# A change to a kernel

A Trainium2 kernel in raw Bass. Each change is traced through the code before it is run; then its result is given, and at the end why.

## The inputs

From the reference program:

~~~python
D_MODEL = 1024
BATCH = 1
SEQ = 256
DEPTH = 1
SSM_EXPAND = 2
D_INNER = SSM_EXPAND * D_MODEL
SSM_HEAD_DIM = 64
SSM_HEADS = D_INNER // SSM_HEAD_DIM
SSM_GROUPS = 4
SSM_STATE = 128
SSM_CONV = 4
SSM_CHUNK = 128
D_CONV = D_INNER + 2 * SSM_GROUPS * SSM_STATE
ATT_HEADS = 16
ATT_HEAD_DIM = 64
ATT_KV_GROUPS = 4
ATT_HPG = ATT_HEADS // ATT_KV_GROUPS
ATT_WIDTH = ATT_HEADS * ATT_HEAD_DIM
KV_WIDTH = ATT_KV_GROUPS * ATT_HEAD_DIM
CMP_BLOCK = 32
CMP_STRIDE = 16
CMP_HIDDEN = 256
SLC_BLOCK = 64
SLC_TOPK = 16
WINDOW = 512
ATT_Q_BLOCK = 64
FORCE_BONUS = 1000.0
N_BRANCH = 2
EPS = 1e-6
NEG_INF = -1e30
IN_SIZES = (D_INNER, D_CONV, SSM_HEADS, ATT_WIDTH, 6 * KV_WIDTH, 3 * ATT_HEADS, ATT_WIDTH, N_BRANCH * D_MODEL)
IN_SPLITS = tuple(int(v) for v in np.cumsum(IN_SIZES)[:-1])
IN_TOTAL = int(sum(IN_SIZES))
kernel_name = 'hybrid_ssd_nsa_griffin_block'
_drawn_inputs = setup_inputs
def setup_inputs(seed: int = 0) -> dict:
    key = jax.random.key(seed)
    ks = jax.random.split(key, 24)
    nl = DEPTH
    def nrm(k, shape, sd):
        return jax.random.normal(k, shape, jnp.float32) * sd
    dt0 = jnp.exp(jax.random.uniform(ks[9], (nl, SSM_HEADS), jnp.float32, math.log(1e-3), math.log(1e-1)))
    fan_cmp = CMP_BLOCK * ATT_HEAD_DIM
    return {
        'x': nrm(ks[0], (BATCH, SEQ, D_MODEL), 1.0),
        'c': nrm(ks[1], (BATCH, D_MODEL), 1.0),
        'w_ada': nrm(ks[2], (nl, D_MODEL, 3 * D_MODEL), 0.5 * D_MODEL ** -0.5),
        'b_ada': nrm(ks[3], (nl, 3 * D_MODEL), 0.01),
        'g_pre': 1.0 + nrm(ks[4], (nl, D_MODEL), 0.05),
        'g_post': 1.0 + nrm(ks[5], (nl, D_MODEL), 0.05),
        'w_in': nrm(ks[6], (nl, D_MODEL, IN_TOTAL), D_MODEL ** -0.5),
        'conv_w': nrm(ks[7], (nl, SSM_CONV, D_CONV), SSM_CONV ** -0.5),
        'conv_b': nrm(ks[8], (nl, D_CONV), 0.01),
        'dt_bias': dt0 + jnp.log(-jnp.expm1(-dt0)),
        'a_log': jnp.log(jax.random.uniform(ks[10], (nl, SSM_HEADS), jnp.float32, 1.0, 16.0)),
        'd_skip': 1.0 + nrm(ks[11], (nl, SSM_HEADS), 0.1),
        'g_ssm_norm': 1.0 + nrm(ks[12], (nl, D_INNER), 0.05),
        'w_ssm_out': nrm(ks[13], (nl, D_INNER, D_MODEL), D_INNER ** -0.5),
        'cmp_pos_k': nrm(ks[14], (nl, CMP_BLOCK, ATT_HEAD_DIM), 0.1),
        'cmp_w1_k': nrm(ks[15], (nl, fan_cmp, CMP_HIDDEN), fan_cmp ** -0.5),
        'cmp_w2_k': nrm(ks[16], (nl, CMP_HIDDEN, ATT_HEAD_DIM), CMP_HIDDEN ** -0.5),
        'cmp_pos_v': nrm(ks[17], (nl, CMP_BLOCK, ATT_HEAD_DIM), 0.1),
        'cmp_w1_v': nrm(ks[18], (nl, fan_cmp, CMP_HIDDEN), fan_cmp ** -0.5),
        'cmp_w2_v': nrm(ks[19], (nl, CMP_HIDDEN, ATT_HEAD_DIM), CMP_HIDDEN ** -0.5),
        'w_nsa_out': nrm(ks[20], (nl, ATT_WIDTH, D_MODEL), ATT_WIDTH ** -0.5),
        'w_out': nrm(ks[21], (nl, D_MODEL, D_MODEL), D_MODEL ** -0.5),
    }
def setup_inputs(seed=0):
    import zlib
    import numpy as np
    out = dict(_drawn_inputs(seed))
    spreads = {}
    factors = {'b_ada': 4.38,
     'conv_b': 8.0,
     'd_skip': 2.923,
     'g_ssm_norm': 2.891,
     'cmp_pos_k': 64.0,
     'cmp_pos_v': 6.157,
     'cmp_w1_k': 5.192,
     'cmp_w2_k': 5.071}
    for name, (base, spread) in spreads.items():
        noise = np.random.default_rng([zlib.crc32(name.encode()), seed]).standard_normal(out[name].shape)
        drawn = base * np.exp(spread * noise) if base else spread * noise
        out[name] = jnp.asarray(drawn.astype(out[name].dtype))
    for name, factor in factors.items():
        out[name] = (out[name] * factor).astype(out[name].dtype)
    return out
~~~

## The kernel

This version passes the check below. Parts that the changes do not touch are left out, as marked.

~~~python
import math
import numpy as np
import concourse.bass as bass
from concourse import mybir
P = 128
SEQ, D_MODEL = 256, 1024
D_INNER, SSM_HEADS, HEAD_DIM, SSM_GROUPS, STATE, CHUNK = 2048, 32, 64, 4, 128, 128
ATT_HEADS, KV_GROUPS, HPG = 16, 4, 4
CMP_BLOCK, CMP_STRIDE, CMP_HIDDEN = 32, 16, 256
N_CMP = (SEQ - CMP_BLOCK) // CMP_STRIDE + 1
EPS = 1e-6
NEG = -1e30
KT = D_MODEL // P
NCHUNK = SEQ // CHUNK
HPC = SSM_HEADS // SSM_GROUPS
QUADS = SSM_HEADS // 4
TPG = 4
D_CONV = D_INNER + 2 * SSM_GROUPS * STATE
OFF_Z = 0
OFF_X = D_INNER
OFF_B = OFF_X + D_INNER
OFF_C = OFF_B + SSM_GROUPS * STATE
OFF_DT = OFF_X + D_CONV
OFF_Q = OFF_DT + SSM_HEADS
OFF_KV = OFF_Q + ATT_HEADS * HEAD_DIM
OFF_GATE = OFF_KV + 6 * KV_GROUPS * HEAD_DIM
OFF_ZA = OFF_GATE + 3 * ATT_HEADS
OFF_MG = OFF_ZA + ATT_HEADS * HEAD_DIM
GATE_ROW = 64
def weight_units():
    units = [("dtg", 0, 0)]
# ... lines 32 to 38 left out
    units += [("q", j, 0) for j in range(8)]
    for n, kind in enumerate(("ks", "kw", "vs", "vw")):
        for j in range(2):
            units += [(kind, j, 0)] + ([("ag", 0, 2 + 2 * n + j)] if n < 3 else [])
# ... lines 43 to 46 left out
UNITS = weight_units()
NATIVE = ("w1k", "w1v", "ag")
CONV = ("b", "c", "x")
LAST_PART = {"w1k": 3, "w1v": 3, "ssm": 1, "ag": 8}
def schedule():
    after = {}
    def put(u, *steps):
        after.setdefault(u, []).extend(steps)
# ... lines 55 to 78 left out
    at = UNITS.index
# ... lines 80 to 84 left out
    put(at(("vw", 1, 0)) + 2, ("vt", 1))
    put(at(("q", 0, 0)) + 1, ("zero", 0))
    put(at(("ag", 0, 7)) + 1, ("agR", 0))
    put(at(("ag", 0, 7)) + 2, ("agT", 0))
    put(at(("q", 7, 0)) + 2, ("cs", 0))
    put(at(("q", 7, 0)) + 4, ("cs2", 0))
    put(at(("q", 7, 0)) + 6, ("ct", 0))
    put(at(("q", 7, 0)) + 7, ("ct", 1))
    t0 = at(("kw", 1, 0)) + 2
# ... lines 94 to 98 left out
    last_h = at(("mg", 15, 0))
    for p in range(ATT_HEADS // 2):
        put(t0 + 8 + 4 * p, ("pv", p))
        put(max(last_h + 3, t0 + 9 + 4 * p), ("osp", p))
# ... lines 103 to 115 left out
STEPS, LATE_STEPS = schedule()
SPLIT_IDX, NATIVE_IDX, TILE_IDX = {}, {}, {}
# ... lines 118 to 124 left out
SPLIT_UNITS = sorted(SPLIT_IDX)
T_STEPS = ("dtT", "acs", "bt", "cb", "xt", "ea", "st", "ssq", "hidT", "kcp", "vcp", "vt", "cs", "ct", "pt", "agT")
T_IDX, S_IDX, Y_IDX, HAPPENS = {}, {}, {}, {}
# ... lines 128 to 148 left out
    elif _kind in ("z", "za", "w1k", "w1v"):
        TH_IDX[(_kind, _j)] = len(TH_IDX)
PAR = {}
def _par(name, n):
    PAR[name] = (PAR["end"][1] if "end" in PAR else 0, (PAR["end"][1] if "end" in PAR else 0) + n)
    PAR["end"] = (0, PAR[name][1])
# ... lines 155 to 158 left out
CST = {}
def _cst(name, n):
    CST[name] = (CST["end"][1] if "end" in CST else 0, (CST["end"][1] if "end" in CST else 0) + n)
    CST["end"] = (0, CST[name][1])
# ... lines 163 to 165 left out
G_BANKS = 3
RAW_SLOTS, HI_SLOTS, LO_SLOTS = 4, 4, 4
FINAL_DVE = 6
AHEAD = LO_SLOTS - 1
def lo_share(n):
    return 7 if UNITS[SPLIT_UNITS[n]][0] in ("x", "z") else 6
def build(nc, xT, par_in, cst_in, alibi_q, alibi_k, w_ada1, wpack, out):
    f32, f32r, bf16 = mybir.dt.float32, mybir.dt.float32r, mybir.dt.bfloat16
    ALU, ACT, AX = mybir.AluOpType, mybir.ActivationFunctionType, mybir.AxisListType
    cursor = [(nc.sbuf_base + 63) // 64 * 64]
    def place(name, shape, dt, at=None):
        size = (int(np.prod(shape[1:])) * (2 if dt == bf16 else 4) + 63) // 64 * 64
        off = cursor[0] if at is None else at
        if at is None:
            cursor[0] += size
        return nc.alloc_sbuf_tensor_at(name, shape, dt, offset=off)
    h_at = cursor[0]
    HH = place("h_hi", [P, KT, SEQ], f32r)
    HL = place("h_lo", [P, KT, SEQ], f32r)
    RAW = place("w_raw", [P, RAW_SLOTS, 1024], f32)
    WH = place("w_hi", [P, HI_SLOTS, 1024], f32r)
    WL = place("w_lo", [P, LO_SLOTS, 1024], f32r)
    PR = place("params", [P, PAR["end"][1]], f32)
    CS = place("consts", [P, CST["end"][1]], f32)
    IDB = place("ident_bf16", [P, P], bf16)
    MSL = place("mask_sl_bf16", [P, P], bf16)
    MQK = place("mask_qk_bf16", [P, P], bf16)
    CW = place("conv_half", [P, 120], f32)
    MOD = place("mod", [P, 16], f32)
    AB = place("ada_scale", [P, 16], f32)
    GG = place("gate_times_g", [P, 2, 8], f32)
    GATE = place("att_gate", [P, 2, ATT_HEADS, 3], f32)
    SM = place("softmax_small", [P, 2, 4, 4], f32)
    ys_at = cursor[0]
    F0 = place("dt_gate_T", [P, SEQ], f32)
    DTT = place("dt_gate_tok", [P, 2, P], f32)
    DT = place("dt", [P, 2, SSM_HEADS], f32)
    DTW = place("dt_work", [P, 6, 2, SSM_HEADS], f32)
    ADT4 = place("adt4", [P, 2, 4, SSM_HEADS], f32)
    HI4 = place("acs_hi", [P, 2, P], f32r)
    TP = place("acs_rows", [P, 2, P], f32)
    ST = place("acs_cols", [P, 2, P], f32r)
    ONZ = place("ones_then_zeros", [P, P], f32r)
    DS = place("decay_to_end", [P, SSM_HEADS], f32)
    AEX = place("exp_a_log", [P, SSM_HEADS], f32)
    HI4X = place("released", [1, 1], f32)
    assert cursor[0] - ys_at >= 8192, cursor[0] - ys_at
    YS = place("y_ssm_out", [P, 8, SEQ], f32, at=ys_at)
    z_at = cursor[0]
    Z = place("z_gate_then_y", [P, 16, SEQ], f32)
    YNH = place("ynorm_hi", [P, 16, SEQ], f32r, at=z_at)
    YNL = place("ynorm_lo", [P, 16, SEQ], f32r)
    ZA = place("z_att_then_o", [P, 8, SEQ], f32)
    q_at = cursor[0]
    QS = place("q_hi_lo", [P, ATT_HEADS, SEQ], f32r)
    KH = place("k_hi", [P, KV_GROUPS, 2, SEQ], f32r)
    KL = place("k_lo", [P, KV_GROUPS, 2, SEQ], f32r)
    V = place("v", [P, 2, 2, KV_GROUPS, HEAD_DIM], f32)
    over_at = cursor[0]
    kb = 1024
    assert over_at + 48 * kb <= 229344, over_at
    ADA = place("w_ada_shift_scale", [P, KT, 2048], f32, at=z_at)
    XT = place("x_T", [P, KT, SEQ], f32, at=over_at)
    SQX = place("x_sq", [P, KT, SEQ], f32, at=over_at + 8 * kb)
    RX = place("rstd_x", [P, 2, SEQ], f32, at=over_at + 16 * kb)
    ROWS = place("ada_rows", [P, 512], f32, at=over_at + 18 * kb)
    XG = place("x_conv_T", [P, 2, TPG, SEQ], f32, at=q_at)
    BTT = place("b_T", [P, 4, SEQ], f32, at=q_at + 8 * kb)
    CTT = place("c_T", [P, 4, SEQ], f32, at=q_at + 12 * kb)
    BTOK = place("b_tok", [P, 4, STATE], f32, at=q_at + 16 * kb)
    XDT = place("x_dt", [P, 2, HPC, HEAD_DIM], f32, at=q_at + 18 * kb)
    XDS = place("x_dt_decay", [P, HPC, HEAD_DIM], f32, at=q_at + 22 * kb)
    STA = place("state", [P, HPC * HEAD_DIM], f32, at=q_at + 24 * kb)
    CB = place("cb_T", [P, 4, 2, P], f32, at=q_at + 26 * kb)
    MV = place("seg_moving", [P, 2, 4, P], f32r, at=over_at)
    EX = place("decay", [P, 2, 4, P], f32, at=over_at + 4 * kb)
    MM = place("cb_decay", [P, 2, 4, P], f32, at=over_at + 8 * kb)
    EA = place("exp_acs", [P, 4, P], f32, at=over_at + 12 * kb)
    CE = place("c_exp_acs", [P, 4, P], f32, at=over_at + 14 * kb)
    SQ = place("y_sq", [P, 4, SEQ], f32, at=over_at + 16 * kb)
    YT = place("y_tmp", [P, 2, SEQ], f32, at=over_at + 20 * kb)
    RN = place("rstd_y", [P, 2, SEQ], f32, at=over_at + 22 * kb)
    BLK = place("cmp_blocks", [P, 2, 16, KV_GROUPS * N_CMP], f32, at=over_at + 24 * kb)
    KVC = place("kv_cmp_T", [P, 4, SEQ], f32, at=over_at + 32 * kb)
    HID = place("cmp_hidden", [P, 2, CMP_HIDDEN], f32, at=over_at + 36 * kb)
    HVR = place("hid_v_T", [P, 2, KV_GROUPS, 4, 32], f32, at=over_at + 38 * kb)
    ACC = place("conv_acc", [P, 2, SEQ], f32, at=over_at + 42 * kb)
    TH = place("tanh_tmp", [P, 2, SEQ], f32, at=over_at + 44 * kb)
    HIDK = place("hid_k_T", [P, 2, 60], f32, at=over_at + 46 * kb)
    KCH = place("k_cmp_hi", [P, KV_GROUPS, 16], f32r, at=over_at + 46 * kb + 512)
    KCL = place("k_cmp_lo", [P, KV_GROUPS, 16], f32r, at=over_at + 46 * kb + 768)
    MT = place("merge_tanh", [P, 16, SEQ], f32, at=over_at)
    CSW = place("cmp_scores", [P, 2, ATT_HEADS, 16], f32, at=ys_at + 4 * kb)
    CSM = place("cmp_small", [P, 3, 2, ATT_HEADS], f32, at=ys_at + 6 * kb)
    E = place("probs", [P, 2, 2, 384], f32, at=over_at + 16 * kb)
    PT = place("probs_T", [P, 2, 2, 384], f32, at=over_at + 22 * kb)
    PC = place("cmp_probs", [P, 2, ATT_HEADS, 32], f32, at=ys_at)
    PCT = place("cmp_probs_T", [P, KV_GROUPS, SEQ], f32, at=over_at + 28 * kb)
    VC = place("v_cmp", [P, KV_GROUPS, 2, P], f32, at=over_at + 32 * kb)
    ALQ = place("alibi_q", [P, ATT_HEADS * SEQ], bf16, at=over_at + 36 * kb)
    ALK = place("alibi_k", [P, 2, SEQ], bf16, at=over_at + 47 * kb)
    VT = place("v_T", [P, 2, SEQ], f32, at=over_at + 44 * kb)
    OH = place("o_hi", [P, 8, SEQ], f32r, at=h_at)
    OL = place("o_lo", [P, 8, SEQ], f32r, at=h_at + 8 * kb)
    MH = place("merged_hi", [P, 8, SEQ], f32r, at=z_at)
    ML = place("merged_lo", [P, 8, SEQ], f32r, at=z_at + 8 * kb)
    MTMP = place("merge_tmp", [P, 2, 2, SEQ], f32, at=over_at + 16 * kb)
    SQO = place("out_sq", [P, 2, SEQ], f32, at=over_at + 20 * kb)
    ROWS2 = place("ada_gate_rows", [P, 256], f32, at=ys_at + 6 * kb + 512)
    RF = place("rstd_out", [P, 2, SEQ], f32, at=over_at + 24 * kb)
    XR = place("x_residual", [P, 8, SEQ], f32, at=over_at + 28 * kb)
    OUT = place("out_T", [P, 8, SEQ], f32, at=q_at - 8 * kb)
    def par(name, lo=0, hi=None):
        a, b = PAR[name]
        return PR[:, a + lo:(b if hi is None else a + hi)]
    def cst(name, lo=0, hi=None):
        a, b = CST[name]
        return CS[:, a + lo:(b if hi is None else a + hi)]
    GB = [nc.alloc_psum_tensor(f"gemm{i}", [P, 512], f32) for i in range(G_BANKS)]
    SB = [nc.alloc_psum_tensor(f"score{i}", [P, 512], f32) for i in range(2)]
    TB = [nc.alloc_psum_tensor(f"small{i}", [P, 512], f32) for i in range(2)]
    YB = nc.alloc_psum_tensor("y_or_o", [P, 512], f32)
    sems = {}
    def sem(name):
        if name not in sems:
            sems[name] = nc.alloc_semaphore(name)
        return sems[name]
# ... lines 293 to 301 left out
    consts_made, zeros = sem("consts_made"), sem("zeros")
# ... lines 303 to 311 left out
    kch_done, kh_done, qh_done, cs_sub, cs_exp, pc_done, max_done, p_done, oh_done, o_split = map(
        sem, ("kch", "kh", "qh", "cs_sub", "cs_exp", "pc", "max", "p", "oh", "o_split"))
    rows2_done, gg_done, mf_done, mh_done, ml_done, osq_full, varf_done, rf_done = map(
        sem, ("rows2", "gg", "mf", "mh", "ml", "osq_full", "varf", "rf"))
    fin_done = [sem("fin_vector"), sem("fin_gpsimd")]
    dve_seq, act_seq, pool_seq = sem("dve_seq"), sem("act_seq"), sem("pool_seq")
    def conv_index(kind, j):
        return {"b": j, "c": 4 + j, "x": 8 + j}[kind]
    def conv_src(kind, j):
        return {"x": j, "b": 16 + j, "c": 20 + j}[kind]
    def conv_dst(kind, j):
        return {"b": BTT, "c": CTT}[kind][:, j, :] if kind != "x" else XG[:, (j // TPG) % 2, j % TPG, :]
    def wait_small_full(eng, key):
        eng.wait_ge(t_full[T_IDX[key] % 2], T_IDX[key] // 2 + 1)
    def wait_small_out(eng, key):
        eng.wait_ge(t_free[T_IDX[key] % 2], T_IDX[key] // 2 + 1)
    def wait_tile_full(eng, tile):
        u = UNITS.index(tile + (LAST_PART.get(tile[0], 0),))
        if u in SPLIT_IDX:
            eng.wait_ge(unit_mm, SPLIT_IDX[u] + 1)
        else:
            eng.wait_ge(native_mm, NATIVE_IDX[u] + 1)
    out_count = {}
    for tile in TILE_IDX:
# ... lines 336 to 338 left out
    def wait_tile_out(eng, tile):
        if tile in out_count:
            eng.wait_ge(g_free[TILE_IDX[tile] % G_BANKS], out_count[tile])
        else:
            eng.wait_ge(gated, TH_IDX[tile] + 1)
    def wait_y_full(eng, key):
        eng.wait_ge(y_full, Y_IDX[key] + 1)
    def wait_y_out(eng, key):
        eng.wait_ge(y_free, Y_IDX[key] + 1)
    def finished_tile(u):
        kind, j, part = UNITS[u]
        return (kind, j) if part == LAST_PART.get(kind, 0) else None
    def compress_blocks(eng, e, b):
        wait_tile_out(eng, ("vc" if b else "kc", 0))
        wait_tile_out(eng, ("vc" if b else "kc", 1))
        pos = PAR["pos_v" if b else "pos_k"][0]
        for g in range(KV_GROUPS):
            rows = slice(64 * (g % 2), 64 * (g % 2) + 64)
            kv = KVC[rows, 2 * b + g // 2, :].rearrange("p (j r n) -> p n r j", r=8, n=2)
            for n in range(2):
                for half in range(2):
                    r = PR[rows, pos + 16 * half + n:pos + 16 * half + 16:2].unsqueeze(2).to_broadcast([64, 8, N_CMP])
                    e.tensor_tensor(BLK[64 * n:64 * n + 64, b, 8 * half:8 * half + 8, N_CMP * g:N_CMP * (g + 1)],
                                    kv[:, n, :, half:half + N_CMP], r, ALU.add).then_inc(blk_done[b], 1)
                    if b:
                        eng.wait_ge(blk_done[b], 4 * g + 2 * n + half + 1)
    with nc.Block() as block:
        @block.sync
        def _(sp):
# ... lines 368 to 370 left out
            for k in range(KT):
# ... lines 372 to 374 left out
                if k == KT - 2:
                    sp.dma_start(RAW[:, 0, :], wpack[0]).then_inc(w_in[0], 16)
            sp.dma_start(RAW[:, 1, :], wpack[1]).then_inc(w_in[1], 16)
            sp.dma_start(CS[:, early:CST["end"][1]], cst_in[:, early:CST["end"][1]]).then_inc(cst2_in_s, 16)
            for u in range(2, len(UNITS)):
                if u >= RAW_SLOTS:
                    v = u - RAW_SLOTS
                    if v in SPLIT_IDX:
                        sp.wait_ge(lo_ready, SPLIT_IDX[v] + 1)
                        sp.wait_ge(lo_rest_ready, SPLIT_IDX[v] + 1)
                    else:
                        sp.wait_ge(native_mm, NATIVE_IDX[v] + 1)
                sp.dma_start(RAW[:, u % RAW_SLOTS, :], wpack[u]).then_inc(w_in[u % RAW_SLOTS], 16)
                if u == UNITS.index(("ks", 0, 0)):
                    wait_small_full(sp, ("vcp", 0, 0))
                    sp.wait_ge(zeros, 8)
                    sp.dma_start(ALQ[0:6].bitcast(mybir.dt.uint16), alibi_q).then_inc(al_in, 16)
                    sp.dma_start(ALK[0:6].bitcast(mybir.dt.uint16), alibi_k).then_inc(al2_in, 16)
                if u == UNITS.index(("out", 0, 0)):
                    wait_y_out(sp, ("pv", 7))
                    sp.dma_start(XR[:], xT).then_inc(xr_in, 16)
            for m, (who, value) in ((6, (1, 1)), (0, (0, 1)), (2, (0, 2)), (4, (0, 3))):
                sp.wait_ge(fin_done[who], value)
                sp.dma_start(out[:, m:m + 2, :], OUT[:, m:m + 2, :]).then_inc(out_done, 16)
            sp.wait_ge(out_done, 4 * 16)
        @block.tensor
        def _(pe):
# ... lines 402 to 415 left out
            pe.wait_ge(zeros, 1)
# ... lines 417 to 419 left out
            def begin_small(key):
                n = T_IDX[key]
                if n >= 2:
                    pe.wait_ge(t_free[n % 2], n // 2)
                return TB[n % 2]
            def end_small(ins, key):
                ins.then_inc(t_full[T_IDX[key] % 2], 1)
# ... lines 427 to 483 left out
            for step in STEPS:
# ... lines 485 to 610 left out
                elif what == "vt":
                    key = step + (0,)
                    bank = begin_small(key)
                    wait_tile_out(pe, ("vw" if i else "vs", 0))
                    wait_tile_out(pe, ("vw" if i else "vs", 1))
                    for kt in range(2):
                        for j in range(2):
# ... lines 618 to 620 left out
                elif what == "cs":
# ... lines 622 to 625 left out
                    pe.wait_ge(zeros, 5)
                    wait_small_out(pe, ("kcp", 0, 0))
                    for qt in range(2):
                        for h in range(ATT_HEADS):
                            o = 256 * qt + 16 * h
                            q = QS[:, h, P * qt:P * qt + P]
                            nc.tensor.matmul(bank[:, o:o + 16], q, KCH[:, h // HPG, :], start=True, stop=False)
                            last = nc.tensor.matmul(bank[:, o:o + 16], q, KCL[:, h // HPG, :], start=False, stop=True)
# ... lines 634 to 647 left out
                        for tile in (("ks", 0), ("ks", 1), ("kw", 0), ("kw", 1)):
# ... lines 649 to 710 left out
        def _(act):
            def split_hi(n):
                u = SPLIT_UNITS[n]
                act.wait_ge(w_in[u % RAW_SLOTS], 16 * (u // RAW_SLOTS + 1))
                if n >= HI_SLOTS:
                    act.wait_ge(unit_mm, n - HI_SLOTS + 1)
                nc.scalar.copy(WH[:, n % HI_SLOTS, :], RAW[:, u % RAW_SLOTS, :]).then_inc(hi_ready, 1)
            def tanh_half(tile, src, rows=P):
                k = TH_IDX[tile]
                if k >= 2:
                    act.wait_ge(gated, k - 1)
                nc.scalar.activation(TH[0:rows, k % 2, :], src, ACT.Tanh, scale=0.5).then_inc(th_full, 1)
            pending = []
            def read_out(tile):
                if tile is None:
                    return
                kind, j = tile
                t = TILE_IDX[tile]
                bank = GB[t % G_BANKS][:, 0:SEQ]
                wait_tile_full(act, tile)
                if kind in CONV:
                    ci, col = conv_index(kind, j), conv_src(kind, j)
                    if ci >= 2:
                        act.wait_ge(gated, max(v for k, v in TH_IDX.items() if k[0] in CONV and conv_index(*k) == ci - 2) + 1)
                    nc.scalar.activation(ACC[:, ci % 2, :], bank, ACT.Identity, bias=CW[:, 96 + col:97 + col],
                                         scale=CW[:, 4 * col + 3:4 * col + 4]).then_inc(conv_acc, 1)
                if pending:
                    prev = pending.pop()
                    ci = conv_index(*prev)
                    wait_tile_out(act, prev)
                    k = TH_IDX[prev]
                    if k >= 2:
                        act.wait_ge(gated, k - 1)
                    nc.scalar.activation(TH[:, k % 2, :], ACC[:, ci % 2, :], ACT.Tanh).then_inc(th_full, 1)
                if kind in CONV:
                    pending.append(tile)
                elif kind == "dtg":
                    nc.scalar.activation(F0[:], bank, ACT.Identity, bias=par("dt_bias")).then_inc(g_free[t % G_BANKS], 1)
                elif kind in ("z", "za"):
                    tanh_half(tile, bank)
                elif kind in NATIVE:
                    tanh_half(tile, GB[t % G_BANKS][0:60, 0:CMP_HIDDEN], 60)
                elif kind in ("kc", "vc"):
                    nc.scalar.copy(KVC[:, j + 2 * (kind == "vc"), :], bank).then_inc(g_free[t % G_BANKS], 1)
                elif kind in ("vs", "vw"):
                    if kind == "vw":
                        wait_small_full(act, ("vt", 0, 0))
                    else:
                        wait_tile_out(act, ("w1v", 0))
                    nc.scalar.copy(VT[:, j, :], bank).then_inc(g_free[t % G_BANKS], 1)
                elif kind in ("ks", "kw"):
                    for half in range(2):
                        for dup in range(2):
                            nc.scalar.copy(KH[64 * dup:64 * dup + 64, 2 * j + half, int(kind == "kw"), :],
                                           GB[t % G_BANKS][64 * half:64 * half + 64, 0:SEQ]).then_inc(kh_done, 1)
                elif kind == "q":
                    for half in range(2):
                        nc.scalar.mul(QS[0:64, 2 * j + half, :], GB[t % G_BANKS][64 * half:64 * half + 64, 0:SEQ],
                                      HEAD_DIM ** -0.5).then_inc(qh_done, 1)
                elif kind == "mg":
                    nc.scalar.activation(MT[:, j, :], bank, ACT.Tanh, scale=0.5).then_inc(g_free[t % G_BANKS], 1)
                elif kind == "nsa":
                    act.wait_ge(mf_done, j + 1)
                    nc.scalar.copy(MH[:, j, :], MTMP[:, j % 2, 1, :]).then_inc(mh_done, 1)
                elif kind == "out":
                    act.wait_ge(gg_done, 1)
                    nc.scalar.mul(OUT[:, j, :], bank, GG[:, 1, j:j + 1])
                    if j >= 2:
                        act.wait_ge(osq_full, j - 1)
                    nc.scalar.activation(SQO[:, j % 2, :], bank, ACT.Square).then_inc(g_free[t % G_BANKS], 1)
# ... lines 781 to 787 left out
            act.wait_ge(zeros, 1)
            act.wait_ge(ada_full, 1)
            for j in range(4):
                nc.scalar.copy(ROWS[32 * j:32 * j + 1, :], SB[0][32 * j:32 * j + 1, :]).then_inc(rows_done, 1)
            for k in range(KT):
                act.wait_ge(h_f32, k + 1)
                nc.scalar.copy(HH[:, k, :], XT[:, k, :]).then_inc(h_hi, 1)
            for n in range(1, AHEAD):
                split_hi(n)
            act.wait_ge(cw_ready, 1)
            done = None
            for step in LATE_STEPS:
# ... lines 800 to 803 left out
                if what == "gemm":
                    if i + AHEAD in SPLIT_IDX:
                        split_hi(SPLIT_IDX[i + AHEAD])
                    read_out(done)
                    done = finished_tile(i)
                elif what == "flush":
                    read_out(done)
                elif what == "dtT":
                    wait_small_full(act, key)
                    nc.scalar.copy(DTT[:], bank[:, 0:2 * P].rearrange("p (c f) -> p c f", c=2)).then_inc(release, 1)
                    wait_small_out(act, key)
                    nc.scalar.activation(GATE[:], DTT[:, :, GATE_ROW:GATE_ROW + 48].rearrange("p c (h n) -> p c h n", n=3),
# ... lines 816 to 860 left out
                elif what == "ynhi":
                    act.wait_ge(ynf_done, i + 1)
                    nc.scalar.copy(YNH[:, i, :], YT[:, i % 2, :]).then_inc(ynh_done, 1)
                elif what == "hidT":
                    wait_small_full(act, key)
                    if i == 0:
                        nc.scalar.mul(HIDK[:].rearrange("p k n -> p (k n)"), bank[:, 0:120], 0.5).then_inc(release, 1)
                    else:
                        act.wait_ge(zeros, 2)
                        for k in range(2):
                            src = bank[:, 60 * k:60 * k + 60].rearrange("p (g j) -> p g j", g=KV_GROUPS).unsqueeze(2)
                            last = nc.scalar.mul(HVR[:, k, :, :, 0:N_CMP], src.to_broadcast([P, KV_GROUPS, 4, N_CMP]), 0.5)
                        last.then_inc(release, 1)
                elif what == "kcp":
                    wait_small_full(act, key)
                    act.wait_ge(zeros, 5)
                    nc.scalar.copy(KCH[:, :, 0:N_CMP], bank[:, 0:60].rearrange("p (g j) -> p g j", g=KV_GROUPS)).then_inc(kch_done, 1)
                elif what == "vcp":
                    wait_small_full(act, key)
                    act.wait_ge(zeros, 3)
                    for hh in range(4):
                        rows = slice(32 * hh, 32 * hh + 32)
                        last = nc.scalar.copy(VC[rows, :, hh // 2, 64 * (hh % 2):64 * (hh % 2) + 64],
                                              bank[rows, 0:256].rearrange("p (g d) -> p g d", g=KV_GROUPS))
                    last.then_inc(release, 1)
                elif what == "vt":
                    wait_small_full(act, key)
                    nc.scalar.copy(V[:, i, :, :, :].rearrange("p k g d -> p (k g d)"), bank[:, :]).then_inc(release, 1)
                elif what == "cs":
                    act.wait_ge(cs_sub, 1)
                    nc.scalar.activation(CSW[:], CSW[:], ACT.Exp).then_inc(cs_exp, 1)
                elif what == "ct":
                    wait_small_full(act, key)
                    nc.scalar.copy(PCT[:, 2 * i:2 * i + 2, :].rearrange("p g q -> p (g q)"), bank[:, :]).then_inc(release, 1)
                elif what == "ex":
                    n, k = S_IDX[("sc", i)], i % 2
                    if i >= 2:
                        wait_small_full(act, ("pt", i - 2, 1))
                    for qt in range(2):
                        act.wait_ge(max_done, 2 * i + qt + 1)
                        nk = P * (qt + 1)
                        for b in range(2):
                            c = 2 * qt + b
                            last = nc.scalar.activation(E[:, k, b, P * qt:P * qt + nk], SB[qt][:, nk * b:nk * b + nk], ACT.Exp,
                                                        bias=SM[:, k, 0, c:c + 1], accum_out=SM[:, k, 1, c:c + 1])
                        last.then_inc(s_free[qt], 1)
                elif what == "pt":
                    wait_small_full(act, key)
                    if i >= 2:
                        wait_y_full(act, ("pv", i // 2 - 1))
                    nc.scalar.copy(PT[:, i % 2, :, 0:SEQ], bank[:, :].rearrange("p (b q) -> p b q", b=2)).then_inc(release, 1)
                elif what == "osp":
                    wait_y_out(act, ("pv", i))
                    nc.scalar.copy(OH[:, i, :], ZA[:, i, :]).then_inc(oh_done, 1)
                elif what == "agR":
                    act.wait_ge(zeros, 7)
                    act.wait_ge(native_mm, NATIVE_IDX[UNITS.index(("ag", 0, KT - 1))] + 1)
                    for j in range(4):
                        nc.scalar.copy(ROWS2[32 * j:32 * j + 1, :], YB[32 * j:32 * j + 1, 0:256]).then_inc(rows2_done, 1)
            act.wait_ge(varf_done, 1)
            nc.scalar.activation(RF[:, 0, :], RF[:, 0, :], ACT.Sqrt).then_inc(rf_done, 1)
        @block.vector
        def _(dve):
            count = [0]
            def link(ins):
                count[0] += 1
                ins.then_inc(dve_seq, 1)
                dve.wait_ge(dve_seq, count[0])
            def split_lo(n):
                u = SPLIT_UNITS[n]
                dve.wait_ge(hi_ready, n + 1)
                if n >= LO_SLOTS:
                    dve.wait_ge(unit_mm, n - LO_SLOTS + 1)
                c = P * lo_share(n)
                nc.vector.tensor_tensor(WL[:, n % LO_SLOTS, 0:c], RAW[:, u % RAW_SLOTS, 0:c], WH[:, n % HI_SLOTS, 0:c],
                                        ALU.subtract).then_inc(lo_ready, 1)
            def gate(tile, out_ap, src, rows=P):
                k = TH_IDX[tile]
                dve.wait_ge(th_full, k + 1)
                if tile[0] in CONV:
                    wait_tile_out(dve, tile)
                nc.vector.scalar_tensor_tensor(out_ap, TH[0:rows, k % 2, :], 1.0, src, ALU.add, ALU.mult).then_inc(gated, 1)
# ... lines 943 to 973 left out
                    gate(tile, HID[0:60, int(kind == "w1v"), :], GB[t % G_BANKS][0:60, 0:CMP_HIDDEN], 60)
# ... lines 975 to 1024 left out
            dve.wait_ge(h_hi, KT)
            nc.vector.tensor_tensor(HL[:, KT - 1, :], XT[:, KT - 1, :], HH[:, KT - 1, :], ALU.subtract).then_inc(h_ready, 1)
            for n in range(1, AHEAD):
                split_lo(n)
            done = None
            for step in LATE_STEPS:
# ... lines 1031 to 1034 left out
                if what == "gemm":
                    if i + AHEAD in SPLIT_IDX:
                        split_lo(SPLIT_IDX[i + AHEAD])
                    read_out(done)
                    done = finished_tile(i)
                elif what == "flush":
                    read_out(done)
                elif what == "acs":
# ... lines 1043 to 1046 left out
                    nc.vector.tensor_copy(TP[0:32], HI4[0:32]).then_inc(cols_ready, 1)
                    nc.vector.tensor_tensor(TP[32:64], acs[32:64], HI4[32:64], ALU.subtract).then_inc(cols_ready, 1)
                    nc.vector.tensor_copy(ST[64:96], HI4[64:96]).then_inc(cols_ready, 1)
                    nc.vector.tensor_tensor(ST[96:128], acs[96:128], HI4[96:128], ALU.subtract).then_inc(cols_ready, 1)
# ... lines 1051 to 1091 left out
                elif what == "ynlo":
                    dve.wait_ge(ynh_done, i + 1)
                    nc.vector.tensor_tensor(YNL[:, i, :], YT[:, i % 2, :], YNH[:, i, :], ALU.subtract).then_inc(yn_done, 1)
                elif what == "blk" and i == 0:
                    compress_blocks(dve, nc.vector, 0)
                elif what == "kcp":
                    dve.wait_ge(kch_done, 1)
                    nc.vector.tensor_tensor(KCL[:, :, 0:N_CMP], bank[:, 0:60].rearrange("p (g j) -> p g j", g=KV_GROUPS),
                                            KCH[:, :, 0:N_CMP], ALU.subtract).then_inc(release, 1)
                elif what == "cs":
                    wait_small_full(dve, key)
                    dve.wait_ge(cst2_in_s, 16)
                    sc = bank[:, :].rearrange("p (t h j) -> p t h j", t=2, h=ATT_HEADS)
                    nc.vector.tensor_tensor(CSW[:], sc, cst("bias_c").rearrange("p (t h j) -> p t h j", t=2, h=ATT_HEADS),
                                            ALU.add).then_inc(release, 1)
                    wait_small_out(dve, key)
                    link(nc.vector.tensor_reduce(CSM[:, 0], CSW[:], AX.X, ALU.max))
                    nc.vector.tensor_tensor(CSW[:], CSW[:], CSM[:, 0].unsqueeze(3).to_broadcast([P, 2, ATT_HEADS, 16]),
                                            ALU.subtract).then_inc(cs_sub, 1)
                elif what == "cs2":
                    dve.wait_ge(cs_exp, 1)
                    dve.wait_ge(zeros, 6)
# ... lines 1114 to 1168 left out
            for m in range(0, FINAL_DVE, 2):
                r = RF[:, 1, :].unsqueeze(1).to_broadcast([P, 2, SEQ])
                link(nc.vector.tensor_tensor(OUT[:, m:m + 2, :], OUT[:, m:m + 2, :], r, ALU.mult))
                nc.vector.tensor_tensor(OUT[:, m:m + 2, :], OUT[:, m:m + 2, :], XR[:, m:m + 2, :], ALU.add).then_inc(fin_done[0], 1)
        @block.gpsimd
        def _(pool):
            made = [0]
            def link(ins):
                made[0] += 1
                ins.then_inc(pool_seq, 1)
                pool.wait_ge(pool_seq, made[0])
            nc.gpsimd.memset(ROWS[:], 0.0).then_inc(zeros, 1)
            pool.wait_ge(zeros, 1)
            for n, (ap, value) in enumerate(((ST[0:64].bitcast(f32), 1.0), (TP[64:128], -1.0), (ONZ[0:64].bitcast(f32), 1.0),
# ... lines 1183 to 1186 left out
            pool.wait_ge(cst2_in_s, 16)
            nc.gpsimd.tensor_copy(IDB[:], cst("ident")).then_inc(consts_made, 1)
            nc.gpsimd.tensor_copy(MSL[:], cst("mask_sl")).then_inc(consts_made, 1)
            nc.gpsimd.tensor_copy(MQK[:], cst("mask_qk")).then_inc(consts_made, 1)
            def split_lo_rest(n):
                u, c = SPLIT_UNITS[n], P * lo_share(n)
                pool.wait_ge(hi_ready, n + 1)
                if n >= LO_SLOTS:
                    pool.wait_ge(unit_mm, n - LO_SLOTS + 1)
                nc.gpsimd.tensor_tensor(WL[:, n % LO_SLOTS, c:1024], RAW[:, u % RAW_SLOTS, c:1024], WH[:, n % HI_SLOTS, c:1024],
                                        ALU.subtract).then_inc(lo_rest_ready, 1)
            for n in range(AHEAD):
                split_lo_rest(n)
            def moving_rows(quad):
                for c in range(2):
                    oh = cst("onehot", 4 * quad, 4 * quad + 4).unsqueeze(2).to_broadcast([P, 4, P])
                    nc.gpsimd.tensor_tensor(MV[:, c, :, :], TP[:, c, :].unsqueeze(1).to_broadcast([P, 4, P]), oh,
                                            ALU.mult).then_inc(mv_done, 1)
            for step in STEPS:
# ... lines 1206 to 1259 left out
                elif what == "blk" and i == 1:
                    nc.gpsimd.memset(HVR[:], 0.0).then_inc(zeros, 1)
                    compress_blocks(pool, nc.gpsimd, 1)
                    pool.wait_ge(blk_done[0], 16)
                    nc.gpsimd.memset(VC[:], 0.0).then_inc(zeros, 1)
                    nc.gpsimd.memset(KCH[:].bitcast(f32), 0.0).then_inc(zeros, 1)
                    nc.gpsimd.memset(KCL[:].bitcast(f32), 0.0).then_inc(zeros, 1)
                elif what == "zero":
                    wait_y_full(pool, ("y", 7))
                    nc.gpsimd.memset(PC[:], 0.0).then_inc(zeros, 1)
                    nc.gpsimd.memset(ROWS2[:], 0.0).then_inc(zeros, 1)
                    wait_small_full(pool, ("vcp", 0, 0))
                    pool.wait_ge(gated, TH_IDX[("w1v", 0)] + 1)
                    nc.gpsimd.memset(ALK[:], 0.0)
                    nc.gpsimd.memset(ALQ[:], 0.0).then_inc(zeros, 1)
            pool.wait_ge(rf_done, 2)
            pool.wait_ge(xr_in, 16)
# ... lines 1277 to 1291 left out
    bias = np.where(valid[:, :, None, :], -slopes[None, None, :, None] * dist[:, :, None, :], f(NEG)).astype(f)
# ... lines 1293 to 1297 left out
    def bf16_bits(v):
        out, rest = [], v.astype(f)
        for _ in range(3):
            bits = rest.view(np.uint32) & np.uint32(0xFFFF0000)
            out.append((bits >> 16).astype(np.uint16))
            rest = (rest - bits.view(f)).astype(f)
        return out
# ... lines 1305 to 1317 left out
    def cols(v, n):
        return v.reshape(n, P).T
    def tile_of(m):
        k, n = m.shape
        return m.reshape(k // P, P, n // P, P).transpose(2, 1, 0, 3)
# ... lines 1323 to 1337 left out
    for u, (kind, j, part) in enumerate(UNITS):
        if kind in w1:
# ... lines 1340 to 1361 left out
def kernel(**inputs):
# ... lines 1363 to 1366 left out
    for name, a in lay_out(inputs).items():
        a = np.ascontiguousarray(a)
        arrays[f"in_{name}"] = a
        args.append(nc.dram_tensor(f"in_{name}", a.shape, mybir.dt.from_np(a.dtype), kind="ExternalInput").ap())
    out = nc.dram_tensor("out_T_dram", (P, KT, SEQ), mybir.dt.float32, kind="ExternalOutput").ap()
# ... lines 1372 to 1376 left out
~~~

## The check

Each version is built for the chip and then run in the instruction-level simulator with its race detector on. The run must end, and the outputs must be finite and agree with the reference within bounds. A version can fail by a data race, a semaphore race, a deadlock, NaN or inf, wrong values, a read of memory that it has not written, or a refusal by the build. The simulator fills memory that was never written with NaN and refuses most reads of bytes that still belong to an earlier tile. The race detector takes semaphore waits and drains, with what follows from them, as order. Queue order serves between TensorE's matmuls and transposes, except in the row-tile case below; on another engine it does not order a compute instruction's write after an earlier compute instruction's read, whatever the distance. It also counts as data races, when nothing orders them, two engines on one PSUM bank and 32-partition quadrant, reads included; two matmuls from different row tiles of one tiling mode into one bank and quadrant; and two Pool instructions in which different Q7 cores both read or both write the same 16 partitions, the cores being counted from each operand's start partition. A wait on an engine's compute instruction covers its earlier compute instructions. Most reads of SBUF or PSUM bytes last written under another tensor's name are refused, padding included.

## Change 1, to the kernel above

~~~diff
--- before.py
+++ after.py
@@ -36,10 +36,10 @@
     units += [("za", j, 0) for j in range(6)]
     units += [("za", 6, 0), ("ag", 0, 0), ("za", 7, 0), ("ag", 0, 1)]
     units += [("w1k", 0, part) for part in range(4)] + [("w1v", 0, part) for part in range(4)]
-    units += [("q", j, 0) for j in range(8)]
-    for n, kind in enumerate(("ks", "kw", "vs", "vw")):
+    for n, kind in enumerate(("ks", "kw", "vs")):
         for j in range(2):
-            units += [(kind, j, 0)] + ([("ag", 0, 2 + 2 * n + j)] if n < 3 else [])
+            units += [(kind, j, 0), ("ag", 0, 2 + 2 * n + j)]
+    units += [("q", j, 0) for j in range(8)] + [("vw", j, 0) for j in range(2)]
     units += [("mg", j, 0) for j in range(16)]
     units += [("ssm", j, part) for j in range(8) for part in range(2)]
     units += [("nsa", j, 0) for j in range(8)] + [("out", j, 0) for j in range(8)]
@@ -82,15 +82,15 @@
     put(at(("w1v", 0, 3)) + 1, ("kcp", 0))
     put(at(("w1v", 0, 3)) + 4, ("vcp", 0))
     put(at(("vs", 1, 0)) + 2, ("vt", 0))
-    put(at(("vw", 1, 0)) + 2, ("vt", 1))
-    put(at(("q", 0, 0)) + 1, ("zero", 0))
+    put(at(("w1v", 0, 3)) + 3, ("zero", 0))
     put(at(("ag", 0, 7)) + 1, ("agR", 0))
     put(at(("ag", 0, 7)) + 2, ("agT", 0))
-    put(at(("q", 7, 0)) + 2, ("cs", 0))
-    put(at(("q", 7, 0)) + 4, ("cs2", 0))
-    put(at(("q", 7, 0)) + 6, ("ct", 0))
-    put(at(("q", 7, 0)) + 7, ("ct", 1))
-    t0 = at(("kw", 1, 0)) + 2
+    q0 = at(("q", 0, 0))
+    put(q0 + 8, ("cs", 0), ("cs", 1))
+    put(q0 + 9, ("cs2", 0))
+    put(q0 + 10, ("vt", 1))
+    put(q0 + 12, ("ct", 0), ("ct", 1))
+    t0 = q0 + 5
     for h in range(ATT_HEADS):
         put(t0 + 2 * h, ("sc", h))
         put(t0 + 1 + 2 * h, ("ex", h))
@@ -98,8 +98,8 @@
         put(t0 + 4 + 2 * h, ("pt", h))
     last_h = at(("mg", 15, 0))
     for p in range(ATT_HEADS // 2):
-        put(t0 + 8 + 4 * p, ("pv", p))
-        put(max(last_h + 3, t0 + 9 + 4 * p), ("osp", p))
+        put(t0 + 8 + 4 * p + (p == 0), ("pv", p))
+        put(max(last_h + 3, t0 + 8 + 4 * p), ("osp", p))
     out0 = UNITS.index(("out", 0, 0))
     for m in range(7):
         put(out0 + 1 + m, ("osq", m))
@@ -252,8 +252,7 @@
     ACC = place("conv_acc", [P, 2, SEQ], f32, at=over_at + 42 * kb)
     TH = place("tanh_tmp", [P, 2, SEQ], f32, at=over_at + 44 * kb)
     HIDK = place("hid_k_T", [P, 2, 60], f32, at=over_at + 46 * kb)
-    KCH = place("k_cmp_hi", [P, KV_GROUPS, 16], f32r, at=over_at + 46 * kb + 512)
-    KCL = place("k_cmp_lo", [P, KV_GROUPS, 16], f32r, at=over_at + 46 * kb + 768)
+    KC = place("k_cmp_hi_lo", [P, KV_GROUPS, 32], f32r, at=over_at + 46 * kb + 512)
     MT = place("merge_tanh", [P, 16, SEQ], f32, at=over_at)
     CSW = place("cmp_scores", [P, 2, ATT_HEADS, 16], f32, at=ys_at + 4 * kb)
     CSM = place("cmp_small", [P, 3, 2, ATT_HEADS], f32, at=ys_at + 6 * kb)
@@ -321,6 +320,9 @@
         return {"x": j, "b": 16 + j, "c": 20 + j}[kind]
     def conv_dst(kind, j):
         return {"b": BTT, "c": CTT}[kind][:, j, :] if kind != "x" else XG[:, (j // TPG) % 2, j % TPG, :]
+    zeroed = ["rows", "hid_v", "v_cmp", "k_cmp", "p_cmp", "rows2", "alibi"]
+    def wait_zeros(eng, name):
+        eng.wait_ge(zeros, zeroed.index(name) + 1)
     def wait_small_full(eng, key):
         eng.wait_ge(t_full[T_IDX[key] % 2], T_IDX[key] // 2 + 1)
     def wait_small_out(eng, key):
@@ -385,9 +387,9 @@
                     else:
                         sp.wait_ge(native_mm, NATIVE_IDX[v] + 1)
                 sp.dma_start(RAW[:, u % RAW_SLOTS, :], wpack[u]).then_inc(w_in[u % RAW_SLOTS], 16)
-                if u == UNITS.index(("ks", 0, 0)):
+                if u == UNITS.index(("q", 0, 0)):
                     wait_small_full(sp, ("vcp", 0, 0))
-                    sp.wait_ge(zeros, 8)
+                    wait_zeros(sp, "alibi")
                     sp.dma_start(ALQ[0:6].bitcast(mybir.dt.uint16), alibi_q).then_inc(al_in, 16)
                     sp.dma_start(ALK[0:6].bitcast(mybir.dt.uint16), alibi_k).then_inc(al2_in, 16)
                 if u == UNITS.index(("out", 0, 0)):
@@ -413,7 +415,7 @@
                                             start=(k == 0), stop=(k == KT - 1))
             last.then_inc(ada_full, 1)
             pe.wait_ge(rows_done, 4)
-            pe.wait_ge(zeros, 1)
+            wait_zeros(pe, "rows")
             for m in range(4):
                 last = nc.tensor.transpose(SB[1][:, P * m:P * m + P], ROWS[:, P * m:P * m + P], ident)
             last.then_inc(modT_full, 1)
@@ -623,14 +625,11 @@
                     bank = begin_small(key)
                     for j in (6, 7):
                         wait_tile_out(pe, ("q", j))
-                    pe.wait_ge(zeros, 5)
+                    wait_zeros(pe, "k_cmp")
                     wait_small_out(pe, ("kcp", 0, 0))
-                    for qt in range(2):
-                        for h in range(ATT_HEADS):
-                            o = 256 * qt + 16 * h
-                            q = QS[:, h, P * qt:P * qt + P]
-                            nc.tensor.matmul(bank[:, o:o + 16], q, KCH[:, h // HPG, :], start=True, stop=False)
-                            last = nc.tensor.matmul(bank[:, o:o + 16], q, KCL[:, h // HPG, :], start=False, stop=True)
+                    for h in range(ATT_HEADS):
+                        last = nc.tensor.matmul(bank[:, 32 * h:32 * h + 32], QS[:, h, P * i:P * i + P], KC[:, h // HPG, :],
+                                                start=True, stop=True)
                     end_small(last, key)
                 elif what == "ct":
                     key = step + (0,)
@@ -785,7 +784,7 @@
             act.wait_ge(varx_done, 1)
             nc.scalar.activation(RX[:, 0, :], RX[:, 0, :], ACT.Sqrt).then_inc(rx_done, 1)
             split_hi(0)
-            act.wait_ge(zeros, 1)
+            wait_zeros(act, "rows")
             act.wait_ge(ada_full, 1)
             for j in range(4):
                 nc.scalar.copy(ROWS[32 * j:32 * j + 1, :], SB[0][32 * j:32 * j + 1, :]).then_inc(rows_done, 1)
@@ -802,10 +801,10 @@
                 bank = TB[T_IDX[key] % 2] if key in T_IDX else None
                 release = t_free[T_IDX[key] % 2] if key in T_IDX else None
                 if what == "gemm":
+                    read_out(done)
+                    done = finished_tile(i)
                     if i + AHEAD in SPLIT_IDX:
                         split_hi(SPLIT_IDX[i + AHEAD])
-                    read_out(done)
-                    done = finished_tile(i)
                 elif what == "flush":
                     read_out(done)
                 elif what == "dtT":
@@ -866,18 +865,18 @@
                     if i == 0:
                         nc.scalar.mul(HIDK[:].rearrange("p k n -> p (k n)"), bank[:, 0:120], 0.5).then_inc(release, 1)
                     else:
-                        act.wait_ge(zeros, 2)
+                        wait_zeros(act, "hid_v")
                         for k in range(2):
                             src = bank[:, 60 * k:60 * k + 60].rearrange("p (g j) -> p g j", g=KV_GROUPS).unsqueeze(2)
                             last = nc.scalar.mul(HVR[:, k, :, :, 0:N_CMP], src.to_broadcast([P, KV_GROUPS, 4, N_CMP]), 0.5)
                         last.then_inc(release, 1)
                 elif what == "kcp":
                     wait_small_full(act, key)
-                    act.wait_ge(zeros, 5)
-                    nc.scalar.copy(KCH[:, :, 0:N_CMP], bank[:, 0:60].rearrange("p (g j) -> p g j", g=KV_GROUPS)).then_inc(kch_done, 1)
+                    wait_zeros(act, "k_cmp")
+                    nc.scalar.copy(KC[:, :, 0:N_CMP], bank[:, 0:60].rearrange("p (g j) -> p g j", g=KV_GROUPS)).then_inc(kch_done, 1)
                 elif what == "vcp":
                     wait_small_full(act, key)
-                    act.wait_ge(zeros, 3)
+                    wait_zeros(act, "v_cmp")
                     for hh in range(4):
                         rows = slice(32 * hh, 32 * hh + 32)
                         last = nc.scalar.copy(VC[rows, :, hh // 2, 64 * (hh % 2):64 * (hh % 2) + 64],
@@ -886,7 +885,7 @@
                 elif what == "vt":
                     wait_small_full(act, key)
                     nc.scalar.copy(V[:, i, :, :, :].rearrange("p k g d -> p (k g d)"), bank[:, :]).then_inc(release, 1)
-                elif what == "cs":
+                elif what == "cs" and i == 1:
                     act.wait_ge(cs_sub, 1)
                     nc.scalar.activation(CSW[:], CSW[:], ACT.Exp).then_inc(cs_exp, 1)
                 elif what == "ct":
@@ -913,7 +912,7 @@
                     wait_y_out(act, ("pv", i))
                     nc.scalar.copy(OH[:, i, :], ZA[:, i, :]).then_inc(oh_done, 1)
                 elif what == "agR":
-                    act.wait_ge(zeros, 7)
+                    wait_zeros(act, "rows2")
                     act.wait_ge(native_mm, NATIVE_IDX[UNITS.index(("ag", 0, KT - 1))] + 1)
                     for j in range(4):
                         nc.scalar.copy(ROWS2[32 * j:32 * j + 1, :], YB[32 * j:32 * j + 1, 0:256]).then_inc(rows2_done, 1)
@@ -1033,10 +1032,10 @@
                 bank = TB[T_IDX[key] % 2] if key in T_IDX else None
                 release = t_free[T_IDX[key] % 2] if key in T_IDX else None
                 if what == "gemm":
+                    read_out(done)
+                    done = finished_tile(i)
                     if i + AHEAD in SPLIT_IDX:
                         split_lo(SPLIT_IDX[i + AHEAD])
-                    read_out(done)
-                    done = finished_tile(i)
                 elif what == "flush":
                     read_out(done)
                 elif what == "acs":
@@ -1096,21 +1095,24 @@
                     compress_blocks(dve, nc.vector, 0)
                 elif what == "kcp":
                     dve.wait_ge(kch_done, 1)
-                    nc.vector.tensor_tensor(KCL[:, :, 0:N_CMP], bank[:, 0:60].rearrange("p (g j) -> p g j", g=KV_GROUPS),
-                                            KCH[:, :, 0:N_CMP], ALU.subtract).then_inc(release, 1)
+                    nc.vector.tensor_tensor(KC[:, :, 16:16 + N_CMP], bank[:, 0:60].rearrange("p (g j) -> p g j", g=KV_GROUPS),
+                                            KC[:, :, 0:N_CMP], ALU.subtract).then_inc(release, 1)
                 elif what == "cs":
                     wait_small_full(dve, key)
                     dve.wait_ge(cst2_in_s, 16)
-                    sc = bank[:, :].rearrange("p (t h j) -> p t h j", t=2, h=ATT_HEADS)
-                    nc.vector.tensor_tensor(CSW[:], sc, cst("bias_c").rearrange("p (t h j) -> p t h j", t=2, h=ATT_HEADS),
-                                            ALU.add).then_inc(release, 1)
+                    sc = bank[:, :].rearrange("p (h n j) -> p h n j", h=ATT_HEADS, n=2)
+                    bias = cst("bias_c").rearrange("p (t h j) -> p t h j", t=2, h=ATT_HEADS)[:, i]
+                    link(nc.vector.tensor_tensor(CSW[:, i], sc[:, :, 1, :], bias, ALU.add))
+                    nc.vector.tensor_tensor(CSW[:, i], sc[:, :, 0, :], CSW[:, i], ALU.add).then_inc(release, 1)
                     wait_small_out(dve, key)
+                    if i == 0:
+                        continue
                     link(nc.vector.tensor_reduce(CSM[:, 0], CSW[:], AX.X, ALU.max))
                     nc.vector.tensor_tensor(CSW[:], CSW[:], CSM[:, 0].unsqueeze(3).to_broadcast([P, 2, ATT_HEADS, 16]),
                                             ALU.subtract).then_inc(cs_sub, 1)
                 elif what == "cs2":
                     dve.wait_ge(cs_exp, 1)
-                    dve.wait_ge(zeros, 6)
+                    wait_zeros(dve, "p_cmp")
                     link(nc.vector.tensor_reduce(CSM[:, 1], CSW[:], AX.X, ALU.add))
                     link(nc.vector.reciprocal(CSM[:, 2], CSM[:, 1]))
                     nc.vector.tensor_tensor(CSM[:, 0], CSM[:, 2], GATE[:, :, :, 0], ALU.mult)
@@ -1178,7 +1180,7 @@
                 ins.then_inc(pool_seq, 1)
                 pool.wait_ge(pool_seq, made[0])
             nc.gpsimd.memset(ROWS[:], 0.0).then_inc(zeros, 1)
-            pool.wait_ge(zeros, 1)
+            wait_zeros(pool, "rows")
             for n, (ap, value) in enumerate(((ST[0:64].bitcast(f32), 1.0), (TP[64:128], -1.0), (ONZ[0:64].bitcast(f32), 1.0),
                                              (ONZ[64:128].bitcast(f32), 0.0))):
                 nc.gpsimd.memset(ap, value).then_inc(consts_made, 1)
@@ -1262,8 +1264,7 @@
                     compress_blocks(pool, nc.gpsimd, 1)
                     pool.wait_ge(blk_done[0], 16)
                     nc.gpsimd.memset(VC[:], 0.0).then_inc(zeros, 1)
-                    nc.gpsimd.memset(KCH[:].bitcast(f32), 0.0).then_inc(zeros, 1)
-                    nc.gpsimd.memset(KCL[:].bitcast(f32), 0.0).then_inc(zeros, 1)
+                    nc.gpsimd.memset(KC[:].bitcast(f32), 0.0).then_inc(zeros, 1)
                 elif what == "zero":
                     wait_y_full(pool, ("y", 7))
                     nc.gpsimd.memset(PC[:], 0.0).then_inc(zeros, 1)
~~~

### Trace

1. Hunks in order.
   - `weight_units`: ks/kw/vs with ag go first, then q, then vw.
   - `schedule`: zero, cs (now two steps), cs2, vt 1, ct, t0, pv 0 and osp move.
   - `KCH`/`KCL` become `KC` [P,4,32] f32r at 46 kb+512.
   - `zeroed`/`wait_zeros` replace literal counts on `zeros`.
   - The alibi DMA moves to unit q0.
   - PE cs: one 32-column matmul per head into a small bank.
   - ACT and DVE gemm steps: `read_out` before the split.
   - ACT/DVE kcp use `KC`; DVE cs adds two halves into `CSW[:, i]`.
   - Pool: one `KC` memset replaces two.

2. Counts on `zeros`. Pool increments: ROWS 1, HVR 2, VC 3, KC 4, PC 5, ROWS2 6, ALQ 7 (ALK has no increment and precedes ALQ). The list gives rows 1, hid_v 2, v_cmp 3, k_cmp 4, p_cmp 5, rows2 6, alibi 7. Every printed wait is converted, and sync's old 8 is now 7. Any wait in unprinted lines cannot be judged.

3. Bytes of `KC`. 4*32*4 = 512, from 46 kb+512 to 47 kb. HIDK takes 2*60*4 = 480 below it and ALK starts at 47 kb. The span is that of the two old tensors, so no neighbour is touched. The memset fills all 32 columns; ACT writes 0:15 and DVE 16:31, so columns 15 and 31 stay zero and nothing unwritten is read. DVE waits `kch_done`, ACT waited k_cmp, and PE waits both k_cmp and `wait_small_out(pe, ("kcp", 0, 0))`.

4. Arithmetic of cs. Old: q·KCH + q·KCL accumulated in PSUM. New: head h takes columns 32h to 32h+31; h=0 is 0:32, h=7 is 224:256, h=15 is 480:512, exactly one bank. Each matmul has start=True and stop=True. The Trainium skill's PSUM page says first_mm clears bits, not data, so the other heads' columns survive. DVE views the bank as (h n j): n=1 is q·lo, n=0 is q·hi. First `CSW[:, i] = sc[...,1,:] + bias`, linked; then `+ sc[...,0,:]`. Each has one PSUM input and one SBUF input, shape [P,16,16]; `bias[:, i]` selects the query tile. The second operation reads `CSW[:, i]` after the link's wait, and is in place element by element. The values agree.

5. Does `continue` at i == 0 lose anything? `release` and `wait_small_out` come before it. At i=1 the reduce reads both halves; half 0 was waited out in its own step. ACT runs Exp only at i == 1, after the single `cs_sub`. `cs_exp` still reaches 1.

6. Unit positions. Let W = index of w1v part 3. New: ks0 W+1, ag2 W+2, ks1 W+3, ag3 W+4, kw0 W+5, kw1 W+7, vs0 W+9, vs1 W+11, ag7 W+12, q0 to q7 W+13 to W+20, vw W+21 and W+22, mg0 W+23, as before. t0 goes from W+17 to W+18.

7. ks0 is read out at step W+2 (formerly W+10) into KH at q_at+16 kb, which as a whole lies over BTOK, XDT and XDS; KL lies over STA and CB, all scan tensors. ACT's write waits for ks0's matmul through `wait_tile_full`, and that covers every earlier PE instruction. Is the scan's last y earlier on PE? Its place is in unprinted lines, but agR reads `YB[32 * j:32 * j + 1, 0:256]` as the sum over ag parts 0 to 7, and the only other printed line with YB is its allocation, under the name y_or_o. Assuming y uses YB, as the bank's name says, y 7 must precede ag 0 or that sum would be spoilt. CB's and XDT's other readers feed y 7's matmuls. The move has room.

8. QS before sc. sc 0 is at W+18 and sc 1 at W+20, now ahead of cs (W+21), whose waits on q6 and q7 used to come first. Are heads 0 and 1 ready? They are tile q0. With `G_BANKS = 3`, q3 at W+16 takes q0's bank, and PE must have that bank released, which follows q0's read-out. So q0 is ordered before sc 0 even if the unprinted sc lines have no q wait. sc 2 is at W+22, after cs and its q6 and q7 waits. ks and kw are waited by the printed loop.

9. cs waits at the tightest spot: PE after gemm W+21 waits q7 out. q7 is read out in ACT's and DVE's gemm step W+21. The table is named `after`, so cs comes behind that gemm on every queue; ACT's wait on `cs_sub` cannot block the read-out. vt 1 at W+23 needs vw1, read out in gemm W+23: same shape. How LATE_STEPS reorders is unprinted.

10. read_out before split. At step i, `read_out` needs PE's unit i-1, whose split was made by step i-4; `split_lo` waits `unit_mm` for a unit no later than i. For its gemm bank, PE's gemm i needs only read-outs from i-2 or earlier. Moving `read_out` first relaxes the loop.

11. Small banks near cs: vt 0 W+13, agT W+14, cs0 and cs1 W+21, pt 0 W+22, vt 1 W+23, pt 1 W+24, ct0 and ct1 W+25, pt 2 W+26. Each waits for the user two back, whose reader comes earlier on its own queue.

12. pv 0 is now at W+27, after pt 2 at W+26, yet ACT's pt 2 waits `wait_y_full(act, ("pv", i // 2 - 1))`, pv 0. Does PE reach pv 0 without ACT passing pt 2? PE transposes pt 2 into banks freed earlier; sc 4 needs ex 3 (W+25); gemm W+27 is mg4, on mg1's bank, read out at ACT step W+25, with its split made at step W+24. No small-bank step lies in between among the printed placements. pv 0's inputs (pt 0, pt 1, vt 1, ct 0 and 1) are earlier on ACT. pt 3 (W+28) and sc 5 come after pv 0. No cycle. pt 4 and pv 1 share W+30, with pt put first.

13. zero at W+3: Pool waits for vcp, on PE after gemm W+4. Splits up to W+6 were issued by Pool's gemm steps before, so PE reaches vcp. sync at q0 waits vcp and alibi, both earlier. agR at W+13 waits rows2 (6), which Pool reaches before its vcp wait.

14. osp p stays at max(W+41, W+26+4p). pv 4 and osp 4 share W+42, with pv put first; ACT waits y out from DVE. VT for vw waits vt 0 full, and for vs waits w1v gated; both still hold. E, PT, PCT and CSW are first written no earlier than before.

15. Weighing: no fault on the printed lines. What remains is unprinted: zeros waits, LATE_STEPS, sc's own waits. The riskiest new access is ACT's early write of KH over XDT and BTOK, closed by `wait_tile_full(act, tile)` together with YB's use by ag. The forecast is a pass; a deadlock from the tighter schedule is the next likeliest outcome.

Verdict before the run: it passes the check (chance of passing: 77 in 100).

### Result

The version passed the check.

## Why change 1 passed

A near version deadlocked:

~~~text
DeadlockException: Deadlock detected!
simulate(): machine quiescent with 21 timeline(s) still parked — deadlock:
  Core 0: SP waits for PE, PE waits for SP.
  Core 0: SP is stuck at I-329 (EventSemaphore, just before kernel.py:393): t_full0 (Sem125) is 16 and must be >= 17. PE I-2568 (Matmult, kernel.py:610) would add 1, but comes 44 instructions after I-2518, where PE is stuck; 19 more instructions would add to it.
  Core 0: PE is stuck at I-2518 (Matmult, kernel.py:437): w_in0 (Sem108) is 256 and must be >= 272. SP I-333 (DMACopy, kernel.py:389) would add 16, but comes 3 instructions after I-329, where SP is stuck; 17 more instructions would add to it.
[cut]
~~~

From that version to this one:

~~~diff
--- before.py
+++ after.py
@@ -388,5 +388,5 @@
                         sp.wait_ge(native_mm, NATIVE_IDX[v] + 1)
                 sp.dma_start(RAW[:, u % RAW_SLOTS, :], wpack[u]).then_inc(w_in[u % RAW_SLOTS], 16)
-                if u == UNITS.index(("ks", 0, 0)):
+                if u == UNITS.index(("q", 0, 0)):
                     wait_small_full(sp, ("vcp", 0, 0))
                     wait_zeros(sp, "alibi")
~~~

The riskiest point is where `sp` pauses its weight stream to load the alibi rows: `wait_small_full(sp, ("vcp", 0, 0))` blocks every later `wpack` load until PE has finished vcp.

With W for w1v part 3, the printed placement puts vcp after gemm W+4. Hunk 1 moves ks 0 from W+9 to W+1, with ag part 2 at W+2. Had the pause stayed at ks 0, SP would stop after loading W+1, while PE needs W+2 to W+4 first.

The near version's run shows this. SP sits in that wait (`t_full0` 16, needs 17). PE sits at a matmul needing `w_in0` at 272. By `16 * (u // RAW_SLOTS + 1)`, that is the 17th load of slot 0, the `wpack` load queued behind SP's wait. It is unit 64, likely ag part 2.

The line `if u == UNITS.index(("q", 0, 0)):` moves the pause to W+13. SP has then issued every load up to W+13, so vcp does not depend on anything behind the pause. In the old order ks 0 stood at W+9, also after W+4.

The deciding rule comes from code and message: a queue runs in order, so a wait must not need data loaded behind it.

On a chip. No chip run of this version is shown, and a pass in the simulator leaves that open.

The trace in hindsight. The forecast was right. Step 13 decided it: "sync at q0 waits vcp and alibi, both earlier" holds, W+4 against W+13, though it never counts which `wpack` loads stand before the pause, which is the reason it holds. Step 10's "relaxes the loop" is false: the swap frees `read_out` from the split's waits and puts the split behind `read_out`'s waits. Step 1's "osp move" is loose: the expression for osp changes, but its positions do not, as step 14 finds. The other recounted positions hold. Step 7 rests on a guess about YB's use by y; steps 2, 9 and 11 lean on left-out lines. The pass settles, for the simulator, the doubts over the unprinted `zeros` waits, LATE_STEPS and sc's own waits.

To carry over. When a change reorders streamed weight units, recheck every point where the loading queue pauses on a compute result: the loads issued before the pause must include all that the result's producer, and the work ahead of it, needs.
